# A change to a kernel

A Trainium2 kernel in Tile. Each change is traced through the code before it is run; then its result is given, and at the end why.

## The inputs

From the reference program:

~~~python
D_MODEL = 1024
BATCH = 1
SEQ = 1024
DEPTH = 1
DEC_BATCH = 1
DEC_SEQ = 256
PAST_LEN = 128
N_FGROUPS = 4
FGROUP_DIM = 64
F_WIDTH = N_FGROUPS * FGROUP_DIM
N_HEADS = 6
QK_NOPE_DIM = 128
QK_ROPE_DIM = 64
V_HEAD_DIM = 128
QK_HEAD_DIM = QK_NOPE_DIM + QK_ROPE_DIM
Q_LORA_RANK = 384
KV_LORA_RANK = 256
ATTN_WIDTH = N_HEADS * V_HEAD_DIM
MIX_WIDTH = F_WIDTH + ATTN_WIDTH
IN_WIDTH = F_WIDTH + Q_LORA_RANK + KV_LORA_RANK + QK_ROPE_DIM
D_FF = ((8 * D_MODEL // 3 + 255) // 256) * 256
ROPE_THETA = 10000.0
EPS = 1e-6
Q_BLOCK = 128
SM_SCALE = 1.0 / math.sqrt(QK_HEAD_DIM)
kernel_name = "fnet_mla_parallel_encoder"
_drawn_inputs = setup_inputs
def setup_inputs(seed: int = 0) -> dict:
    key = jax.random.key(seed)
    ks = jax.random.split(key, 16)
    f32 = jnp.float32
    def w(k, shape, fan_in):
        return jax.random.normal(k, shape, f32) * (fan_in ** -0.5)
    def gain(k, shape):
        return 1.0 + 0.02 * jax.random.normal(k, shape, f32)
    return {
        "x_prompt": jax.random.normal(ks[0], (BATCH, SEQ, D_MODEL), f32),
        "x_sample": jax.random.normal(ks[1], (DEC_BATCH, DEC_SEQ, D_MODEL), f32),
        "norm_mix_g": gain(ks[2], (DEPTH, D_MODEL)),
        "w_in": w(ks[3], (DEPTH, D_MODEL, IN_WIDTH), D_MODEL),
        "q_norm_g": gain(ks[4], (DEPTH, Q_LORA_RANK)),
        "w_q_up": w(ks[5], (DEPTH, Q_LORA_RANK, N_HEADS * QK_HEAD_DIM), Q_LORA_RANK),
        "kv_norm_g": gain(ks[6], (DEPTH, KV_LORA_RANK)),
        "w_kv_up": w(ks[7], (DEPTH, KV_LORA_RANK, N_HEADS * (QK_NOPE_DIM + V_HEAD_DIM)), KV_LORA_RANK),
        "w_out": w(ks[8], (DEPTH, MIX_WIDTH, D_MODEL), MIX_WIDTH),
        "norm_ffn_g": gain(ks[9], (DEPTH, D_MODEL)),
        "w_gate": w(ks[10], (DEPTH, D_MODEL, D_FF), D_MODEL),
        "w_up": w(ks[11], (DEPTH, D_MODEL, D_FF), D_MODEL),
        "w_down": w(ks[12], (DEPTH, D_FF, D_MODEL), D_FF),
        "final_norm_g": gain(ks[13], (D_MODEL,)),
    }
def setup_inputs(seed=0):
    import zlib
    import numpy as np
    out = dict(_drawn_inputs(seed))
    spreads = {}
    factors = {'norm_mix_g': 6.766,
     'q_norm_g': 8.0,
     'kv_norm_g': 8.0,
     'norm_ffn_g': 4.049,
     'final_norm_g': 2.742}
    for name, (base, spread) in spreads.items():
        noise = np.random.default_rng([zlib.crc32(name.encode()), seed]).standard_normal(out[name].shape)
        drawn = base * np.exp(spread * noise) if base else spread * noise
        out[name] = __import__('jax').numpy.asarray(drawn.astype(out[name].dtype))
    for name, factor in factors.items():
        out[name] = (out[name] * factor).astype(out[name].dtype)
    return out
~~~

## The kernel

This version passes the check below. Parts that the changes do not touch are left out, as marked.

~~~python
import math
from contextlib import ExitStack
import concourse.bass as bass
import concourse.tile as tile
from concourse import mybir
from concourse._compat import with_exitstack
from concourse.masks import make_identity
F32 = mybir.dt.float32
F32R = mybir.dt.float32r
AF = mybir.ActivationFunctionType
ALU = mybir.AluOpType
AX = mybir.AxisListType
P = 128
D = 1024
T = 1280
S0, S1 = 1024, 256
TC = [(0, 512), (512, 512), (1024, 256)]
KD = D // P
FW, QR, KVR, RD, VD = 256, 384, 256, 64, 128
H = 6
KQ, KKV = QR // P, KVR // P
# ... lines 22 to 25 left out
def f(ap):
    return ap.bitcast(F32)
@with_exitstack
def encoder_kernel(ctx, tc, A, out):
# ... lines 30 to 33 left out
                mybir.EngineType.PE,
                mybir.EngineType.Activation,
                mybir.EngineType.DVE,
                mybir.EngineType.Pool,
            }
        )
    )
# ... lines 41 to 47 stand in the diff
        return f"{s}_{uid[0]}"
    def wtile(shape, dt, s="w"):
        return sb.tile(shape, dt, tag="w", bufs=n_w, name=nm(s))
    def vtile(shape, dt, s="v"):
        return sb.tile(shape, dt, tag="s", bufs=n_s, name=nm(s))
    def pair(n, s):
        if n <= 256:
            t = vtile([P, 2, n], F32R, s)
            return (t[:, 0, :], t[:, 1, :])
        return (vtile([P, n], F32R, s), vtile([P, n], F32R, s))
# ... lines 58 to 64 stand in the diff
        return vtile(shape, F32, "araw")
    def bank(n=512, s="mm"):
        return ps.tile([P, n], F32, tag="mm", bufs=4, name=nm(s))
    def big(s="sc"):
        flip[0] ^= 1
        return ps.tile([P, 1024], F32, tag=f"sc{flip[0]}", bufs=1, name=nm(s))
    def act_copy(o, i, scale=None):
        if scale is None:
            nc.scalar.activation(o, i, AF.Copy)
        else:
            nc.scalar.activation(o, i, AF.Copy, scale=scale)
    def sub_lo(eng, o, i, hi):
        eng.tensor_tensor(o, i, f(hi), op=ALU.subtract)
# ... lines 78 to 86 stand in the diff
                nc.tensor.matmul(o[:, c], L[a], R[b][:, c], start=first and i == 0 and j == 0, stop=end, skip_group_check=again)
    nc.scalar.preload_act_table_set("natural_log_exp_and_others")
    ident = sb.tile([P, P], F32, name="ident")
    make_identity(nc, ident)
    ones_r = sb.tile([P, P], F32R, name="ones_r")
    nc.vector.memset(f(ones_r), 1.0)
    eps = sb.tile([P, 1], F32, name="eps")
    nc.vector.memset(eps, EPS)
    gains = sb.tile([P, 31], F32, name="gains")
    nc.scalar.dma_start(gains, A["gains"])
    g_mix, g_q, g_kv, g_ffn, g_fin = (
        gains[:, 0:8], gains[:, 8:11], gains[:, 11:13], gains[:, 13:21], gains[:, 21:29],
    )
    alt = sb.tile([P, 2], F32R, name="alt")
    act_copy(alt, gains[:, 29:31])
    rope_cs = vtile([P, 8, 2, 32], F32, "rope_cs")
    dft = pair(256, "dft")
    rcol = sb.tile([P, 10], F32, name="rcol")
    krst, krt, krw = {}, {}, {}
    def wload(src, n):
        r = wraw(n)
        nc.sync.dma_start(r, src)
        return r
    def wsplit(r, n):
        t = wtile([P, 2, n], F32R, "whl")
        act_copy(t[:, 0, :], r)
        sub_lo(nc.gpsimd, t[:, 1, :], r, t[:, 0, :])
        return t
    class Weights:
        def __init__(self, specs):
            self.specs, self.raw, self.hl, self.nl, self.ns, self.end = specs, {}, {}, 0, 0, len(specs)
        def load(self, upto):
            while self.nl < min(upto, self.end):
                src, n = self.specs[self.nl]
                self.raw[self.nl] = wload(src, n)
                self.nl += 1
        def split(self, upto, ahead=2):
            while self.ns < min(upto, len(self.specs)):
                self.load(self.ns + 1)
                self.hl[self.ns] = wsplit(self.raw.pop(self.ns), self.specs[self.ns][1])
                self.ns += 1
                self.load(self.ns + ahead)
        def get(self, i):
            assert i in self.hl, i
            return self.hl[i]
    class Rstd:
        def __init__(self, acc, n, dim):
            self.acc, self.n, self.dim = acc, n, dim
        def pre(self):
# ... lines 136 to 150 stand in the diff
            nc.scalar.activation(r0, a, AF.Exp, scale=-0.5)
            self.t = (b, a, r0)
        def post_op(self, i):
            n = self.n
            b, a, r0 = self.t
            if i == 0:
                self.v = vtile([P, n], F32, "var")
                nc.vector.tensor_scalar(self.v, b[:, :n], 1.0 / self.dim, EPS, op0=ALU.mult, op1=ALU.add)
            elif i == 1:
                nc.vector.tensor_tensor(a, r0, r0, op=ALU.mult)
            elif i == 2:
                nc.vector.scalar_tensor_tensor(a, a, -0.5, self.v, op0=ALU.mult, op1=ALU.mult)
            else:
                self.r = vtile([P, n], F32, "rstd")
                nc.vector.scalar_tensor_tensor(self.r, a, 1.5, r0, op0=ALU.add, op1=ALU.mult)
        def post(self):
            for i in range(4):
                self.post_op(i)
            return self.r
    WA, WB, wa2, wb2, wr = [None] * KD, [None] * KD, [None], [None], {}
    X, xr, xacc = {}, {}, {}
    def load_w(k):
        wr[k] = wraw(960)
        for c0, c1 in ((0, 512), (512, 960)) if k == 0 else ((0, 960),):
            nc.sync.dma_start(wr[k][:, c0:c1], A["w_in"][k * P : (k + 1) * P, c0:c1])
            if c0 == 0 and k < 2:
                load_x(0, k)
    def split_w(k, part):
        if part == 0:
            if k % 2 == 0:
                wa2[0] = wtile([P, 2, 2, 512], F32R, "wA")
            t = WA[k] = wa2[0][:, k % 2]
            r = wr[k][:, 0:512]
        else:
            if k % 2 == 0:
                wb2[0] = wtile([P, 2, 2, 448], F32R, "wB")
# ... lines 187 to 189 left out
        act_copy(t[:, 0, :], r, scale=g)
        nc.vector.scalar_tensor_tensor(t[:, 1, :], r, g, f(t[:, 0, :]), op0=ALU.mult, op1=ALU.subtract)
    def load_x(t, k):
        t0, n = TC[t]
        xr[t, k] = araw([P, n])
        nc.sync.dma_start(xr[t, k], A["x"][k * P : (k + 1) * P, t0 : t0 + n])
    def split_x(t, k, eng):
        n = TC[t][1]
        r = xr.pop((t, k))
        x = pair(n, "x")
# ... lines 200 to 214 left out
    rb, aout, raws, cacc, CN, U = {}, {}, {}, {}, {}, {}
# ... lines 216 to 231 left out
        rb[t] = xch[t].post()
# ... lines 233 to 265 left out
    def proj_U(t, j):
        b = bank()
        for k in range(KD):
            w = WB[k]
            L = sl(X[t, k], j * P, (j + 1) * P)
            mm3(b[:, :320], L, (w[:, 0, 128:448], w[:, 1, 128:448]), k == 0, k == KD - 1)
        ub[t, j] = b
    def evac_U(t, j):
# ... lines 274 to 287 left out
        src = b[:, 256:320].rearrange("p (a b) -> p a b", a=2)
        nc.vector.tensor_scalar(krw[t][:, j], src, r, None, op0=ALU.mult)
    def rope_k(t):
# ... lines 291 to 294 left out
        ca, sa = tmp([P, nj, 2, 32]), tmp([P, nj, 2, 32])
# ... lines 296 to 306 left out
    def fold_U(q, eng):
        a, b, c, d = (UQ[i] for i in range(4))
        if q == 0:
            for n, (x, y, op) in enumerate(
                ((a, d, ALU.add), (b, c, ALU.add), (a, d, ALU.subtract), (c, b, ALU.subtract))
            ):
                FU[n] = vtile([P, 512], F32, "fu")
                eng.tensor_tensor(FU[n], x, y, op=op)
            return
        i, op = (q - 1) // 2 * 2, ALU.add if q % 2 else ALU.subtract
        x, y = (a, c) if i == 0 else (b, d)
        e = vtile([P, 512], F32, "eu")
        eng.tensor_tensor(e, FU[i], FU[i + 1], op=op)
        eng.tensor_tensor(e[0:1, 0:256], x[0:1, 0:256], y[0:1, 0:256], op=op)
        if q % 2:
            eu2[0] = wtile([P, 2, 2, 512], F32R, "E")
        t = eu2[0][:, (q - 1) % 2]
        o = EU[q - 1] = (t[:, 0, :], t[:, 1, :])
        eng.tensor_copy(o[0], e)
        sub_lo(eng, o[1], e, o[0])
    def rcols(t):
        t0, n = TC[t]
        b = bank()
        nj = n // P
        for j in range(nj):
            nc.tensor.transpose(b[:, 32 * j : 32 * j + 32], rb[t][0:32, j * P : (j + 1) * P], ident[0:32, 0:32])
# ... lines 333 to 335 left out
    wkv = [(A["wkv"][:, 1024 * p : 1024 * (p + 1)], 1024) for p in range(3)]
    wspec = wkv[:1]
    ikv = [0]
    iq = len(wspec)
    wspec += [(A["wq"][:, 768 * i : min(768 * (i + 1), 3456)], min(768, 3456 - 768 * i)) for i in range(5)]
    ib = len(wspec)
    wspec += [(A["basis"][n * P : (n + 1) * P, :], 1024) for n in range(2)] + [(A["basis_s"], 512)]
# ... lines 343 to 349 stand in the diff
    W.end = idn
    def kr_transpose(t):
        t0, n = TC[t]
        b = bank()
        for j in range(n // P):
            src = krt[t][:, j].rearrange("p a c -> p (a c)")
            nc.tensor.transpose(b[:, j * P : (j + 1) * P], src, ident)
        krst[t] = vtile([P, n], F32R, "krst")
        act_copy(krst[t][0:64, :], b[0:64, :n])
        h = tmp([P, n], F32R)
        act_copy(h[64:128, :], b[64:128, :n])
        nc.vector.tensor_tensor(krst[t][64:128, :], b[64:128, :n], f(h[64:128, :]), op=ALU.subtract)
    def late_consts():
        nc.sync.dma_start(rope_cs.rearrange("p a b c -> p (a b c)"), A["rope"])
        d = tmp([P, 256])
        nc.sync.dma_start(d, A["dft"])
        act_copy(dft[0], d)
# ... lines 367 to 369 left out
    dummy = vtile([P, 512], F32R, "dummy")
    nc.vector.memset(f(dummy), 1.0)
    warm = bank()
    for i in range(9):
        nc.tensor.matmul(warm, ones_r, dummy, start=i == 0, stop=i == 8)
# ... lines 375 to 475 left out
    def q_rope(r, t):
        t0, n = TC[t]
        c0 = t0 if t < 2 else 0
        b = bank()
        for k in range(KQ):
            mm3(b[:, :n], wq_piece(r, (k * P, (k + 1) * P)), CN[t, k], k == 0, k == KQ - 1)
        s = vtile([P, n], F32, "qs")
        nc.vector.tensor_tensor(s, b[:, :n], rope_c[:, c0 : c0 + n], op=ALU.mult)
        w = vtile([P, n], F32, "qw")
        for lo, hi in ((slice(0, 64), slice(64, 128)), (slice(64, 128), slice(0, 64))):
            nc.vector.tensor_tensor(w[lo, :], b[hi, :n], rope_s[hi, c0 : c0 + n], op=ALU.mult)
        nc.gpsimd.tensor_tensor(s, s, w, op=ALU.add)
        nc.sync.dma_start(qd[r, t, 1], s)
    def q_nope(t, h):
        t0, n = TC[t]
        b = bank()
        for k in range(KQ):
            mm3(b[:, :n], wq_piece(3 + h, (k * P, (k + 1) * P)), CN[t, k], k == 0, k == KQ - 1)
        s = tmp([P, n])
        act_copy(s, b[:, :n])
        nc.scalar.dma_start(qd[h, t, 0], s)
    mixd = {}
    for c in range(8):
        for t, (t0, n) in enumerate(TC):
            mixd[c, t] = dr.tile([P, n], F32, name=f"mix{c}_{t}")
    def store_mix(c, t, s):
        nc.gpsimd.dma_start(mixd[c, t], s)
    def channel_dft(c, half, lo_hl, hi_hl, tl):
        Dc, Ds = sl(dft, 0, 128), sl(dft, 128, 256)
        s = bank()
        if half == 512:
            ab = big()
# ... lines 508 to 515 stand in the diff
        y = [tmp([P, half]) for _ in range(2)]
        act_copy(y[0][:, 0:1], a[:, 0:1])
        act_copy(y[1][:, 0:1], s[:, 0:1])
        def put(i, o, k0, k1, step):
            ks = slice(k0, k1, step)
            n = abs(k1 - k0)
            op = ALU.add if i else ALU.subtract
            nc.vector.tensor_tensor(y[i][:, o : o + n], a[:, ks], bs[:, ks], op=op)
        if len(tl) == 2:
            put(0, 1, 1, 257, 1)
            put(0, 257, 511, 256, -1)
            put(1, 1, 511, 255, -1)
            put(1, 257, 1, 256, 1)
            for i, t in enumerate(tl):
                store_mix(c, t, y[i])
        else:
            put(0, 1, 1, half, 1)
            put(1, 1, half - 1, 0, -1)
            for i in range(2):
                fresh.append((mixd[c, tl[0]][:, i * half : (i + 1) * half], y[i]))
    rd = {(h, t): dr.tile([1, TC[t][1]], F32, name=f"rs{h}_{t}") for h in range(H) for t in range(3)}
# ... lines 537 to 544 left out
    def kproj(h, t, now=True):
        t0, n = TC[t]
        w = W.get(ikv[h // 2])
# ... lines 548 to 555 left out
    def vproj(hp, t, j, now=True):
# ... lines 557 to 559 left out
        for kk in range(KKV):
            L = sl(CN[t, KQ + kk], j * P, (j + 1) * P)
            o = 512 + kk * 256
            mm3(b[:, :256], L, (w[:, 0, o : o + 256], w[:, 1, o : o + 256]), kk == 0, kk == KKV - 1)
        for a in range(2):
# ... lines 565 to 567 left out
            v, src = sl(Vt[h, t], j * P, (j + 1) * P), b[:, a * P : (a + 1) * P]
# ... lines 569 to 603 left out
    class Block:
# ... lines 605 to 638 left out
        def exp(self, i):
            b, w = self.sc.pop(i)
            if i == 0:
                self.sums = sb.tile([P, 4, 2], F32, tag="sm", bufs=4, name=nm("sm"))
            sm = self.sums[:, i, :]
            self.done += 1
            if not self.moved:
                if i % 2 == 0:
                    make = wtile if w > 256 else vtile
# ... lines 648 to 652 left out
                self.parts = [wtile([P, 2, 8, 4, 32], F32, "P") for _ in range(2)]
            src = b.rearrange("p (k c j) -> p k c j", c=4, j=32)
# ... lines 655 to 659 left out
        def inverse(self):
            r = sb.tile([P, 4], F32, tag="rs", bufs=4, name=nm("rs"))
            q = self.nq
            if self.moved:
                nc.vector.tensor_tensor(r[:, :q], self.sums[:, :q, 0], self.sums[:, :q, 1], op=ALU.add)
                nc.vector.reciprocal(r[:, :q], r[:, :q])
            else:
                nc.vector.reciprocal(r[:, :q], self.sums[:, :q, 0])
            nc.sync.dma_start(rd[self.h, self.t].rearrange("o (q p) -> p (o q)", p=P), r[:, :q])
        def spread(self):
            self.r = vtile([P, self.n], F32, "r")
            nc.sync.dma_start(self.r, rd[self.h, self.t].broadcast_to([P, self.n]))
        def move(self, a):
            if a % 2 == 0:
                self.Y.append(wtile([P, 2, 8, 4, 32], F32, "Y"))
            for c in range(4):
                nc.sync.dma_start(
                    self.Y[a // 2][32 * c : 32 * c + 32, a % 2], self.parts[c // 2][32 * a : 32 * a + 32, c % 2]
                )
        def squares(self, kp):
            o = wraw(1024)
            for a in range(2):
                src = self.Y[a][:, :, 2 * kp : 2 * kp + 2].rearrange("p a k q i -> p (k q) a i")
                dst = o.rearrange("p (k a i) -> p k a i", a=4, i=32)[:, :, 2 * a : 2 * a + 2, :]
                nc.vector.transpose(dst, src)
            return o[:, 0:512], o[:, 512:1024]
        def trans(self, kc):
            b = bank()
            for j in range(self.nq):
                nc.tensor.transpose(b[:, j * P : (j + 1) * P], self.P[j][:, kc * P : (kc + 1) * P], ident)
            return b[:, : self.n]
        def pv(self, kc, pt):
            if self.acc is None:
# ... lines 693 to 699 stand in the diff
                if (self.h, self.t) in KEPT:
                    o = MX[2 + self.h, self.t] = pair(self.n, "mx")
                    act_copy(o[0], s)
                    sub_lo(nc.vector, o[1], s, o[0])
                else:
                    fresh.append((mixd[2 + self.h, self.t], s))
    blocks = [Block(h, t) for h in range(H) for t in range(3)]
    S = [(n, i) for n, b in enumerate(blocks) for i in range(b.nq)]
    V = [(b, kp) for b in blocks for kp in range(b.nk // 2)]
    extra = {}
    first = {}
    for s, (n, i) in enumerate(S):
        first.setdefault(n, s)
    def at(s, fn):
        extra.setdefault(s, []).append(fn)
    for n, b in enumerate(blocks):
        if n + 1 < len(blocks):
            nx = blocks[n + 1]
            at(max(first[n] - QL, 0), lambda nx=nx: qload(nx.h, nx.t))
            for i in range(2):
                at(first[n + 1] - 2 - QS + i, lambda nx=nx, i=i: qsplit(nx.h, nx.t, i))
        if b.t == 1 and b.h % 2 == 0 and b.h + 2 < H:
            at(first[n], lambda h=b.h: W.load(ikv[h // 2 + 1] + 1))
            at(first[n] + 6, lambda h=b.h: W.split(ikv[h // 2 + 1] + 1, 0))
        if b.t == 1:
            h = b.h + 1
            if h < H:
                fl = [lambda h=h, t=t: kproj(h, t, False) for t in range(3)]
                if h % 2 == 0:
                    fl += [lambda h=h, t=t, j=j: vproj(h // 2, t, j, False) for t in range(3) for j in range(TC[t][1] // P)]
                for k, fn in enumerate(fl):
                    at(first[n] + k * 6 // len(fl), fn)
# ... lines 732 to 744 left out
        for _ in range(min(k, len(moves))):
            b, a = moves.pop(0)
            b.move(a)
    def step(cur, more=()):
        nonlocal pend, prev, turned, count
        new, turned, pop, room = list(turned), [], None, 1
        count += 1
        full, last = False, None
        heads, short[:] = short[:], []
        while V and room > 0:
# ... lines 755 to 757 left out
            if b.moved and b.ready is not None and count >= b.ready:
                pop = V.pop(0)
# ... lines 760 to 771 left out
        for pt, (b, kc, src) in zip(pts, new):
# ... lines 773 to 776 left out
        for pt, (b, kc, src) in zip(pts, new):
# ... lines 778 to 781 left out
        if prev is not None:
            last = blocks[prev[0]]
# ... lines 784 to 789 left out
        for b, kc, pt in pend:
# ... lines 791 to 864 left out
    R, Rh = [], {}
    for c in range(2):
        r = big()
        for j in range(2):
            w = W.get(ib + j)
            for q in range(4):
                qs = slice(q * 256, (q + 1) * 256)
                L = sl(EU[q], j * 256 + c * P, j * 256 + (c + 1) * P)
# ... lines 873 to 882 left out
        for hf in range(2):
            Rh[c, hf] = pair(512, "R")
            src = r[:, hf * 512 : (hf + 1) * 512].rearrange("p (a k) -> p a k", a=2)
# ... lines 886 to 892 left out
    for c in range(2):
        for n in range(2):
            L = sl(U[n], c * P, (c + 1) * P)
# ... lines 896 to 912 left out
    Ha, Hb, HV, hacc, HN = {}, {}, {}, {}, {}
    hd = [dr.tile([P, 1024], F32, name=f"hd{m}") for m in range(8)]
    hd2 = dr.tile([P, 8, 256], F32, name="hd2")
    def hview(m, t):
        if (m, t) in HV:
            return HV[m, t]
        if t < 2:
            return Ha[m // 2][:, m % 2, t * 512 : (t + 1) * 512]
        return Hb[0][:, m, :]
    def square_sum(acc, m, t):
        n = TC[t][1]
        if m == 0:
            acc[t] = vtile([P, n], F32, "hacc")
            nc.scalar.activation(acc[t], hview(m, t), AF.Square)
        else:
            q = tmp([P, n])
            nc.scalar.activation(q, hview(m, t), AF.Square)
            nc.gpsimd.tensor_tensor(acc[t], acc[t], q, op=ALU.add)
    xres = {}
    def load_res(m, t):
        t0, n = TC[t]
        xres[m, t] = araw([P, n])
        nc.sync.dma_start(xres[m, t], A["x"][m * P : (m + 1) * P, t0 : t0 + n])
    def out_proj(w, m, t):
        n = TC[t][1]
        b = bank()
        for c in range(8):
            mm3(b[:, :n], (w[:, 0, c * P : (c + 1) * P], w[:, 1, c * P : (c + 1) * P]), MX[c, t], c == 0, c == 7)
        if t == 0 and m % 2 == 0:
            Ha[m // 2] = wtile([P, 2, 1024], F32, "h")
        elif t == 2 and m == 0:
            Hb[0] = wtile([P, 8, 256], F32, "hb")
        nc.vector.tensor_tensor(hview(m, t), b[:, :n], xres.pop((m, t)), op=ALU.add)
        square_sum(hacc, m, t)
        if t == 1:
# ... lines 948 to 979 stand in the diff
        load_res(m + 1, 0) if m < 7 else load_res(0, 1)
        out_proj(W.get(io + m), m, 0)
        step(None)
        mload(m, 1) if m < 7 else None
        mload(m, 2) if m < 7 else None
        if m:
            msplit(m - 1, 1, nc.vector)
            msplit(m - 1, 2, nc.vector)
# ... lines 988 to 1024 stand in the diff
        if q < 2 * NB and q not in raws2:
            src = A["w_up" if q % 2 else "w_gate"]
            raws2[q] = [wload(src[f_ * P : (f_ + 1) * P, :], 1024) for f_ in (q // 2 * 2, q // 2 * 2 + 1)]
    def prep(upto):
        while done[0] < min(upto, len(seq)):
            n = done[0]
            fp, k, name = seq[n]
# ... lines 1032 to 1074 stand in the diff
        gate = state[fp, 0]
        fa, fb = 2 * fp, 2 * fp + 1
        add = lambda o, x, y: nc.vector.tensor_tensor(o, x, y, op=ALU.add)
        def finish(key, dst):
            if k == 0:
                nc.scalar.activation(st[key], st[key], AF.Silu)
            else:
                put(dst, st[key], gate[key])
        if name == "A11":
# ... lines 1084 to 1104 stand in the diff
        elif name == "S3":
            block_product(st["Y"], L, B["T3"], True, True)
            add(st["22"], st["22"], st["Y"])
            finish("22", ad[fb, 1])
        elif name == "S4":
            block_product(st["Z"], L, B["B22"], False, True)
            add(st["12"], st["21"], st["Z"])
            finish("12", ad[fa, 1])
        elif name == "A22":
# ... lines 1114 to 1145 stand in the diff
            for t in range(2):
                araws[f_, t] = araw([P, 512])
                nc.sync.dma_start(araws[f_, t], ad[f_, t])
        araws[2 * fp, 2] = araw([P, 512])
        nc.sync.dma_start(araws[2 * fp, 2], ad2[fp])
    def split_a(fp, t):
        for f_ in (2 * fp, 2 * fp + 1)[: 2 if t < 2 else 1]:
            o = split(pair(512, "at"), araws.pop((f_, t)), nc.vector)
            if t < 2:
                AT[f_, t] = o
            else:
                AT[f_, 2], AT[f_ + 1, 2] = sl(o, 0, 256), sl(o, 256, 512)
    def down(fps, m, t):
        o = bank()[:, : TC[t][1]]
        fs = [f_ for fp in fps for f_ in (2 * fp, 2 * fp + 1)]
# ... lines 1161 to 1190 stand in the diff
        k = len(ms)
        o = vtile([P, k, n], F32, "o")
        for i, m in enumerate(ms):
            g = g_fin[:, m : m + 1]
            if on_pool:
                nc.gpsimd.tensor_tensor(o[:, i], hg[t, m], fch[t].r, op=ALU.mult)
            else:
                nc.vector.scalar_tensor_tensor(o[:, i], hview(m, t), g, fch[t].r, op0=ALU.mult, op1=ALU.mult)
        nc.sync.dma_start(out[ms[0] * P : (ms[-1] + 1) * P, t0 : t0 + n].rearrange("(k p) n -> p k n", p=P), o)
    def scale_h(t, m):
        hg[t, m] = vtile([P, TC[t][1]], F32, "hg")
        act_copy(hg[t, m], hview(m, t), scale=g_fin[:, m : m + 1])
# ... lines 1203 to 1246 stand in the diff
    out_norm(2, (2, 3))
    out_norm(2, (4,))
    out_norm(2, (7,), True)
def _order():
    import numpy as np
    a = np.arange(256)
    b = np.concatenate([[256], np.arange(511, 256, -1)])
    return np.concatenate([a, b, a + 512, b + 512])
def _layout(inputs):
# ... lines 1256 to 1272 left out
    w_out = g("w_out")[0].reshape(8, 128, 8, 128).transpose(2, 1, 0, 3).reshape(1024, 1024)
# ... lines 1274 to 1295 left out
    c1, s1 = cs[:, 0].T, cs[:, 1].T
# ... lines 1297 to 1306 left out
def kernel(**inputs):
# ... lines 1308 to 1312 left out
    A = {
# ... lines 1314 to 1324 left out
~~~

## The check

Each version is built for the chip and then run in the instruction-level simulator with its race detector on. The run must end, and the outputs must be finite and agree with the reference within bounds. A version can fail by a data race, a semaphore race, a deadlock, NaN or inf, wrong values, a read of memory that it has not written, or a refusal by the build. The simulator fills memory that was never written with NaN and refuses most reads of bytes that still belong to an earlier tile. Tile gives a tile its slot at its first write; tiles of one tag take their slots in the order in which the code first writes them, while other ready work may be reordered; a deadlock over slots is found when the kernel is built. The race detector takes semaphore waits and drains, with what follows from them, as order. Queue order serves between TensorE's matmuls and transposes, except in the row-tile case below; on another engine it does not order a compute instruction's write after an earlier compute instruction's read, whatever the distance. It also counts as data races, when nothing orders them, two engines on one PSUM bank and 32-partition quadrant, reads included; two matmuls from different row tiles of one tiling mode into one bank and quadrant; and two Pool instructions in which different Q7 cores both read or both write the same 16 partitions, the cores being counted from each operand's start partition. A wait on an engine's compute instruction covers its earlier compute instructions. Most reads of SBUF or PSUM bytes last written under another tensor's name are refused, padding included.

## Change 1, to the kernel above

~~~diff
--- before.py
+++ after.py
@@ -41,7 +41,7 @@
     sb = ctx.enter_context(tc.tile_pool(name="sb", bufs=1))
     ps = ctx.enter_context(tc.tile_pool(name="ps", bufs=1, space=bass.MemoryType.PSUM))
     dr = ctx.enter_context(tc.tile_pool(name="dr", bufs=1, space=bass.MemoryType.DRAM))
-    n_w, n_s = 9, 61
+    n_w, n_s = 9, 60
     uid, flip = [0], [0]
     def nm(s):
         uid[0] += 1
@@ -58,7 +58,7 @@
     def sl(hl, a, b):
         return (hl[0][:, a:b], hl[1][:, a:b])
     def tmp(shape, dt=F32, s="tmp"):
-        return sb.tile(shape, dt, tag="tmp", bufs=4, name=nm(s))
+        return sb.tile(shape, dt, tag="tmp", bufs=5, name=nm(s))
     def wraw(n):
         return sb.tile([P, n], F32, tag="wraw", bufs=4, name=nm("wraw"))
     def araw(shape):
@@ -78,9 +78,9 @@
     def split_ps(hl, src):
         act_copy(hl[0], src)
         sub_lo(nc.vector, hl[1], src, hl[0])
-    def mm3(o, L, R, first, last, again=False):
+    def mm3(o, L, R, first, last, again=False, whole=False):
         n = o.shape[-1]
-        parts = [slice(0, 256), slice(256, 512)] if n == 512 else [slice(0, n)]
+        parts = [slice(0, 256), slice(256, 512)] if n == 512 and not whole else [slice(0, n)]
         for i, (a, b) in enumerate(((0, 0), (0, 1), (1, 0))):
             for j, c in enumerate(parts):
                 end = last and i == 2 and j == len(parts) - 1
@@ -136,15 +136,19 @@
             self.hl = pair(self.n, "ssq")
             act_copy(self.hl[0], self.acc)
             sub_lo(nc.vector, self.hl[1], self.acc, self.hl[0])
-        def mid(self):
+        def sum(self, b):
             n = self.n
-            b = bank()
             if isinstance(self.acc, list):
                 for i, q in enumerate(self.acc):
                     nc.tensor.matmul(b[:, :n], f(ones_r), q, start=i == 0, stop=i == len(self.acc) - 1)
             else:
                 nc.tensor.matmul(b[:, :n], ones_r, self.hl[0], start=True, stop=False)
                 nc.tensor.matmul(b[:, :n], ones_r, self.hl[1], start=False, stop=True)
+        def mid(self, b=None):
+            n = self.n
+            if b is None:
+                b = bank()
+                self.sum(b)
             a = vtile([P, n], F32, "ln")
             nc.scalar.activation(a, b[:, :n], AF.Ln, bias=eps, scale=1.0 / self.dim)
             r0 = vtile([P, n], F32, "r0")
@@ -343,7 +347,7 @@
     ikv += [len(wspec), len(wspec) + 1]
     wspec += wkv[1:]
     io = len(wspec)
-    wspec += [(A["w_out"][m * P : (m + 1) * P, :], 1024) for m in range(8)] * 3
+    wspec += [(A["w_out"][m * P : (m + 1) * P, :], 1024) for m in range(8)] * 2
     idn = len(wspec)
     wspec += [(A["w_down"][ff * P : (ff + 1) * P, :], 1024) for ff in range(NF)]
     W = Weights(wspec)
@@ -508,8 +512,8 @@
             a, b = ab[:, 0:512], ab[:, 512:1024]
         else:
             a, b = bank(), bank()
-        mm3(a[:, :half], Dc, lo_hl, True, True)
-        mm3(b[:, :half], Ds, hi_hl, True, True)
+        mm3(a[:, :half], Dc, lo_hl, True, True, whole=True)
+        mm3(b[:, :half], Ds, hi_hl, True, True, whole=True)
         mm3(s[:, 0:2], Dc, sl(hi_hl, 0, 2), True, True)
         bs = tmp([P, half])
         act_copy(bs, b[:, :half])
@@ -693,7 +697,7 @@
                 self.acc = bank()
             kt, j = (kc // 4, kc % 4) if self.t < 2 else (2, kc)
             v = Vt[self.h, kt]
-            mm3(self.acc[:, : self.n], sl(v, j * P, (j + 1) * P), pt, kc == 0, kc == self.nk - 1)
+            mm3(self.acc[:, : self.n], sl(v, j * P, (j + 1) * P), pt, kc == 0, kc == self.nk - 1, whole=True)
             if kc == self.nk - 1:
                 s = tmp([P, self.n])
                 nc.vector.tensor_tensor(s, self.acc[:, : self.n], self.r, op=ALU.mult)
@@ -948,32 +952,30 @@
             nc.sync.dma_start(hd[m], Ha[m // 2][:, m % 2, :])
         elif t == 2 and m == 7:
             nc.sync.dma_start(hd2, Hb[0])
-    hch, C0 = {}, {}
-    def scaled(m, t, make):
-        c = make([P, TC[t][1]], F32, "c")
+    hch = {}
+    def scaled(o, m, t):
         g = g_ffn[:, m : m + 1]
-        nc.vector.scalar_tensor_tensor(c, hview(m, t), g, hch[t].r, op0=ALU.mult, op1=ALU.mult)
-        return c
+        nc.vector.scalar_tensor_tensor(o, hview(m, t), g, hch[t].r, op0=ALU.mult, op1=ALU.mult)
     def split(o, c, eng):
         act_copy(o[0], c)
         sub_lo(eng, o[1], c, o[0])
         return o
     B = {k: [None] * 4 for k in ("B11", "B21", "B22", "T1", "T2", "T3", "T4")}
-    tt = {}
-    def combos(j):
-        ca, cb = scaled(j, 1, vtile), scaled(j + 4, 1, vtile)
-        s1, s2, s3, s4 = (vtile([P, 512], F32, "ts") for _ in range(4))
-        c0, c1 = C0.pop(j), C0.pop(j + 4)
-        nc.vector.tensor_tensor(s1, ca, c0, op=ALU.subtract)
-        nc.vector.tensor_tensor(s2, cb, s1, op=ALU.subtract)
-        nc.vector.tensor_tensor(s3, cb, ca, op=ALU.subtract)
-        nc.vector.tensor_tensor(s4, c1, s2, op=ALU.subtract)
-        if j % 2 == 0:
-            for k in ("T3", "T4"):
-                tt[k] = wtile([P, 2, 2, 512], F32R, "tt")
-        for i, (k, c) in enumerate((("T2", s2), ("T1", s1), ("T3", s3), ("B22", cb), ("T4", s4))):
-            o = (tt[k][:, j % 2, 0], tt[k][:, j % 2, 1]) if k in tt else pair(512, "b")
-            B[k][j] = split(o, c, nc.gpsimd if k == "B22" else nc.vector)
+    C0 = {}
+    def low(c):
+        return (vtile([P, 512], F32R, "b"), c)
+    def split_block(k, eng):
+        for o in B[k]:
+            split(o, f(o[1]), eng)
+    def chunk0(m):
+        C0[m] = vtile([P, 512], F32R, "b")
+        scaled(f(C0[m]), m, 0)
+        B["B21" if m > 3 else "B11"][m % 4] = split(pair(512, "b"), f(C0[m]), nc.gpsimd if m > 3 else nc.vector)
+    def plain2(m):
+        g = g_ffn[:, m : m + 1]
+        o = HN[m, 2] = pair(256, "hn")
+        act_copy(o[0], hview(m, 2), scale=g)
+        nc.vector.scalar_tensor_tensor(o[1], hview(m, 2), g, f(o[0]), op0=ALU.mult, op1=ALU.subtract)
     load_res(0, 0)
     for m in range(8):
         W.split(io + m + 2)
@@ -988,37 +990,34 @@
     assert not V and not pend
     hch[0] = Rstd(hacc[0], 512, D)
     hch[0].pre()
-    for m in range(8):
-        W.split(io + 8 + m + 2)
-        load_res(m + 1, 1) if m < 7 else load_res(0, 2)
-        out_proj(W.get(io + 8 + m), m, 1)
+    for m in range(10):
+        W.split(min(io + 8 + m + 2, idn))
+        if m < 8:
+            load_res(m + 1, 1) if m < 7 else None
+            out_proj(W.get(io + 8 + m), m, 1)
+        if m == 7:
+            hch[1] = Rstd(hacc[1], 512, D)
+            hch[1].pre()
+        if m > 0 and m < 9:
+            load_res(m - 1, 2)
+        if m == 9:
+            hch[1].mid()
+        if m > 1:
+            out_proj(W.get(io + 6 + m), m - 2, 2)
+            plain2(m - 2)
         if m == 0:
             hch[0].mid()
             hch[0].post()
         elif m < 5:
-            for k in (m - 1, m + 3):
-                C0[k] = scaled(k, 0, vtile)
-            for k in (m - 1, m + 3):
-                B["B11" if k < 4 else "B21"][k % 4] = split(pair(512, "b"), C0[k], nc.vector if k < 4 else nc.gpsimd)
-    hch[1] = Rstd(hacc[1], 512, D)
-    hch[1].pre()
-    for m in range(8):
-        W.split(min(io + 16 + m + 2, idn))
-        load_res(m + 1, 2) if m < 7 else None
-        out_proj(W.get(io + 16 + m), m, 2)
-        if m == 0:
-            hch[1].mid()
-            hch[1].post()
-        elif m in (2, 4, 6):
-            combos(m // 2 - 1)
-    hch[2] = Rstd(hacc[2], 256, D)
-    hch[2].pre()
+            chunk0(m - 1)
+            chunk0(m + 3)
     NB = NF // 2
     ad = {(f_, t): dr.tile([P, 512], F32, name=f"a{f_}_{t}") for f_ in range(NF) for t in range(2)}
     ad2 = [dr.tile([P, 512], F32, name=f"b{fp}") for fp in range(NB)]
-    NAMES = ("A11", "S2", "S1", "A12", "S3", "S4", "A21", "A22")
-    LATE = ("S2", "S1", "S3", "S4", "A21", "A22")
-    seq = [(0, k, n) for n in ("A11", "A12") for k in (0, 1)] + [(0, k, n) for k in (0, 1) for n in LATE]
+    FIRST = ("A11", "A12", "A21", "A22")
+    LATE = ("S2", "S1", "S3", "S4", "A22")
+    NAMES = ("A11", "A21", "S2", "S1", "A12", "S3", "S4", "A22")
+    seq = [(0, k, n) for n in FIRST + LATE for k in (0, 1)]
     seq += [(fp, k, n) for fp in range(1, NB) for k in (0, 1) for n in NAMES]
     raws2, piece, sums, done = {}, {}, {}, [0]
     def load_pair(q):
@@ -1032,43 +1031,53 @@
             q = 2 * fp + k
             load_pair(q)
             ra, rb = raws2[q]
-            blocks2 = {"A11": ra[:, :512], "A12": ra[:, 512:], "A21": rb[:, :512], "A22": rb[:, 512:]}
-            def made(x, y, op):
-                s = tmp([P, 512])
-                nc.vector.tensor_tensor(s, x, y, op=op)
-                return s
+            blk = {"A11": ra[:, :512], "A12": ra[:, 512:], "A21": rb[:, :512], "A22": rb[:, 512:]}
+            blk |= {"S3": blk["A11"], "S1": blk["A21"], "S4": blk["A12"], "S2": sums.get(q)}
+            eng = nc.vector if fp else nc.gpsimd
+            def made(o, x, y, op):
+                eng.tensor_tensor(blk[o], blk[x], blk[y], op=op)
             if name == "S2":
-                sums["S1"] = made(blocks2["A21"], blocks2["A22"], ALU.add)
-                sums["S2"] = made(sums["S1"], blocks2["A11"], ALU.subtract)
-            elif name == "S3":
-                sums["S3"] = made(blocks2["A11"], blocks2["A21"], ALU.subtract)
+                made("S3", "A11", "A21", ALU.subtract)
+                made("S1", "A21", "A22", ALU.add)
+                blk["S2"] = sums[q] = tmp([P, 512])
+                made("S2", "A22", "S3", ALU.subtract)
             elif name == "S4":
-                sums["S4"] = made(blocks2["A12"], sums["S2"], ALU.subtract)
-            src = blocks2[name] if name in blocks2 else sums[name]
+                made("S4", "A12", "S2", ALU.subtract)
             if n % 2 == 0:
                 piece["tile"] = wtile([P, 2, 2, 512], F32R, "wo")
             o = piece["tile"][:, n % 2]
-            piece[n] = split((o[:, 0], o[:, 1]), src, nc.gpsimd)
+            piece[n] = split((o[:, 0], o[:, 1]), blk[name], nc.gpsimd)
             done[0] += 1
-            if name == "A22":
+            if name == "A22" and (fp or n > 8):
                 load_pair(q + 2)
     state = {}
     def block_product(o, L, R, first, last, again=None):
         for j in range(4):
             ks = slice(j * P, (j + 1) * P)
             mm3(o, (L[0][:, ks], L[1][:, ks]), R[j], first and j == 0, last and j == 3, not first if again is None else again)
-    def rest(st, name, L):
-        if name not in ("A11", "A12", "A21", "A22"):
+    def rest(n):
+        fp, k, name = seq[n]
+        if name not in FIRST:
             return
-        if "G" not in st:
+        st, L = state[fp, k], piece[n]
+        if name == "A11":
             st["G"] = bank()
         i, h = int(name[1]) - 1, int(name[2]) - 1
         R = [HN[4 * h + j, 2] for j in range(4)]
         block_product(st["G"][:, i * 256 : (i + 1) * 256], L, R, name == "A11", i == 1 or h == 1, i == 1)
+        if name == "A22":
+            g = st["2"] = tmp([P, 2, 256])
+            r = hch[2].r.rearrange("p (o n) -> p o n", o=1).broadcast_to([P, 2, 256])
+            nc.vector.tensor_tensor(g, st["G"].rearrange("p (o n) -> p o n", o=2), r, op=ALU.mult)
+            g = st["2"] = g.rearrange("p o n -> p (o n)")
+            if k == 0:
+                nc.scalar.activation(g, g, AF.Silu)
+            else:
+                put(ad2[fp], g, state[fp, 0]["2"])
     def put(dst, o, g):
         nc.vector.tensor_tensor(g, g, o, op=ALU.mult)
         nc.sync.dma_start(dst, g)
-    def run(n, chunk2=True):
+    def run(n):
         fp, k, name = seq[n]
         L = piece[n]
         st = state.setdefault((fp, k), {})
@@ -1084,21 +1093,27 @@
             xy = big()
             st["X"], st["Y"] = xy[:, :512], xy[:, 512:]
             block_product(st["X"], L, B["B11"], True, True)
-            st["12"] = vtile([P, 512], F32, "c12")
+            if fp:
+                e = wtile([P, 4, 512], F32, "e")
+                st["12"], st["21"], st["22"], st["11"] = (e[:, i] for i in range(4))
+            else:
+                st["12"] = tmp([P, 512])
             act_copy(st["12"], st["X"])
         elif name == "S2":
             block_product(st["Y"], L, B["T2"], True, True)
-            st["21"] = vtile([P, 512], F32, "c21")
+            if not fp:
+                e = wtile([P, 2, 512], F32, "e")
+                st["21"], st["22"] = (e[:, i] for i in range(2))
             add(st["21"], st["12"], st["Y"])
         elif name == "S1":
             st["Z"] = bank()
             block_product(st["Z"], L, B["T1"], True, True)
-            st["22"] = vtile([P, 512], F32, "c22")
             add(st["22"], st["21"], st["Z"])
         elif name == "A12":
             block_product(st["X"], L, B["B21"], False, True)
             if k == 0:
-                st["11"] = vtile([P, 512], F32, "c11")
+                if not fp:
+                    st["11"] = tmp([P, 512])
                 nc.scalar.activation(st["11"], st["X"], AF.Silu)
             else:
                 put(ad[fa, 0], st["X"], gate["11"])
@@ -1114,32 +1129,58 @@
             block_product(st["Y"], L, B["T4"], False, True)
             add(st["21"], st["21"], st["Y"])
             finish("21", ad[fb, 0])
-        if chunk2:
-            rest(st, name, L)
-            if name == "A22":
-                if k == 0:
-                    st["2"] = vtile([P, 512], F32, "g2")
-                    nc.scalar.activation(st["2"], st["G"], AF.Silu)
-                else:
-                    put(ad2[fp], st["G"], gate["2"])
     load_pair(0)
     load_pair(1)
     prep(4)
-    combos(3)
-    run(0, False)
-    run(1, False)
+    run(0)
+    run(1)
+    hch[1].post()
+    for j in range(4):
+        B["T3"][j], B["B22"][j] = low(vtile([P, 512], F32R, "b")), low(vtile([P, 512], F32R, "b"))
+        scaled(f(B["T3"][j][1]), j, 1)
+        scaled(f(B["B22"][j][1]), j + 4, 1)
+    hch[2] = Rstd(hacc[2], 256, D)
+    hch[2].pre()
+    run(2)
     hch[2].mid()
+    prep(8)
+    def combine(o, x, y):
+        nc.vector.tensor_tensor(f(o), f(x), f(y), op=ALU.subtract)
+    t4 = wtile([P, 4, 512], F32R, "t4")
+    for j in range(4):
+        ca, cb = B["T3"][j][1], B["B22"][j][1]
+        B["T1"][j] = low(C0.pop(j))
+        combine(B["T1"][j][1], ca, B["T1"][j][1])
+        B["T2"][j] = low(vtile([P, 512], F32R, "b"))
+        combine(B["T2"][j][1], cb, B["T1"][j][1])
+        B["T4"][j] = (t4[:, j], C0.pop(j + 4))
+        combine(B["T4"][j][1], B["T4"][j][1], B["T2"][j][1])
+    split_block("T2", nc.vector)
+    run(3)
     hch[2].post()
-    for m in range(8):
-        HN[m, 2] = split(pair(256, "hn"), scaled(m, 2, tmp), nc.gpsimd if m % 2 else nc.vector)
-    run(2, False)
-    run(3, False)
-    prep(8)
-    for n in (0, 2, 1, 3):
-        rest(state[0, n % 2], seq[n][2], piece[n])
-    for n in range(4, len(seq)):
+    rest(0)
+    rest(2)
+    split_block("T1", nc.vector)
+    rest(1)
+    rest(3)
+    prep(10)
+    for j in range(4):
+        combine(B["T3"][j][1], B["B22"][j][1], B["T3"][j][1])
+    for n in range(4, 8):
+        rest(n)
+    prep(14)
+    split_block("T3", nc.vector)
+    run(8)
+    run(9)
+    split_block("B22", nc.vector)
+    run(10)
+    run(11)
+    split_block("T4", nc.vector)
+    for n in range(12, len(seq)):
         prep(n + 6)
         run(n)
+        if seq[n][0]:
+            rest(n)
     AT, araws = {}, {}
     def load_a(fp):
         for f_ in (2 * fp, 2 * fp + 1):
@@ -1161,30 +1202,55 @@
         for f_ in fs:
             w = W.get(idn + f_)
             mm3(o, (w[:, 0, m * P : (m + 1) * P], w[:, 1, m * P : (m + 1) * P]), AT[f_, t], f_ == fs[0], f_ == fs[-1])
-        nc.vector.tensor_tensor(hview(m, t), hview(m, t), o, op=ALU.add)
+        if fs[0] == 0:
+            if t < 2:
+                HV[m, t] = vtile([P, 512], F32, "h2")
+            elif m % 2 == 0:
+                h2 = vtile([P, 2, 256], F32, "h2")
+                HV[m, 2], HV[m + 1, 2] = h2[:, 0], h2[:, 1]
+            if m % 2:
+                act_copy(HV[m, t], o)
+            else:
+                nc.vector.tensor_copy(HV[m, t], o)
+        else:
+            nc.vector.tensor_tensor(hview(m, t), hview(m, t), o, op=ALU.add)
+    hres = {}
+    def load_h(m):
+        for t in range(2):
+            hres[m, t] = araw([P, 512])
+            nc.sync.dma_start(hres[m, t], hd[m][:, t * 512 : (t + 1) * 512])
+        hres[m, 2] = araw([P, 256])
+        nc.sync.dma_start(hres[m, 2], hd2[:, m, :])
+    def add_res(m):
+        for t in range(3):
+            nc.gpsimd.tensor_tensor(HV[m, t], HV[m, t], hres.pop((m, t)), op=ALU.add)
+    LAST = (NB - 3, NB - 2, NB - 1)
     load_a(0)
     for t in range(3):
         split_a(0, t)
-    for t in range(2):
-        for m in range(8):
-            HV[m, t] = vtile([P, 512], F32, "h2")
-            nc.sync.dma_start(HV[m, t], hd[m][:, t * 512 : (t + 1) * 512])
-    for m in range(0, 8, 2):
-        h2 = vtile([P, 2, 256], F32, "h2")
-        nc.sync.dma_start(h2, hd2[:, m : m + 2, :])
-        HV[m, 2], HV[m + 1, 2] = h2[:, 0], h2[:, 1]
     W.end = len(wspec)
     W.split(idn + 2)
     load_a(1)
-    for fp in range(NB - 2):
+    for fp in range(LAST[0]):
+        final = fp == LAST[0] - 1
         for t in range(3):
             split_a(fp + 1, t)
+            if final and t:
+                split_a(fp + 1 + t, 0)
             for m in range(8):
                 down((fp,), m, t)
                 if t == 0 and m == 2:
                     W.split(idn + 2 * fp + 4)
-                if t == 1 and m == 0:
+                if m == 0 and (t == 0 if final else t == 1):
                     load_a(fp + 2)
+                if m == 1 and t == 1 and final:
+                    load_a(fp + 3)
+                if final and t == 1 and m == 5 or final and t == 2 and m == 2:
+                    W.split(idn + 2 * fp + 4 + 2 * t)
+                if t == 1 and m == 4:
+                    load_h(fp)
+                if t == 0 and m == 0 and 0 < fp:
+                    add_res(fp - 1)
     fch, facc, hg = {}, {}, {}
     def out_norm(t, ms, on_pool=False):
         t0, n = TC[t]
@@ -1203,44 +1269,53 @@
     def end_chunk(t):
         fch[t] = Rstd(facc[t], TC[t][1], D)
         fch[t].pre()
-    fps = (NB - 2, NB - 1)
-    for t in range(3):
-        split_a(NB - 1, t)
-    W.split(len(wspec))
+    add_res(LAST[0] - 1)
     for m in range(8):
-        down(fps, m, 0)
+        down(LAST, m, 0)
+        if m in (1, 4):
+            split_a(LAST[1 + m // 4], 1)
         square_sum(facc, m, 0)
     end_chunk(0)
+    split_a(LAST[1], 2)
     for m in range(8):
-        down(fps, m, 1)
+        down(LAST, m, 1)
         square_sum(facc, m, 1)
+        if m == 1:
+            fch[0].mid()
         if m == 2:
-            fch[0].mid()
-        if m > 2 and m < 7:
-            fch[0].post_op(m - 3)
+            fch[0].post()
+            split_a(LAST[2], 2)
+            for k in range(4, 8):
+                scale_h(0, k)
+        if 2 < m < 7:
+            out_norm(0, (m - 3,))
+            out_norm(0, (m + 1,), True)
     end_chunk(1)
-    for m in range(4, 8):
-        scale_h(0, m)
-    for m in range(4):
-        out_norm(0, (m,))
-        out_norm(0, (m + 4,), True)
-    sq = []
+    sq, b2 = [], None
     for m in range(8):
-        down(fps, m, 2)
+        down(LAST, m, 2)
         sq.append(vtile([P, 256], F32, "sq"))
         nc.scalar.activation(sq[m], hview(m, 2), AF.Square)
         if m == 1:
             fch[1].mid()
+        if m == 2:
             fch[1].post()
             for k in range(4, 8):
                 scale_h(1, k)
-        if m > 3:
-            out_norm(1, (m,), True)
-            out_norm(1, (m - 4,))
-    fch[2] = Rstd(sq, 256, D)
-    fch[2].mid()
-    for m in range(5, 8):
-        scale_h(2, m)
+            b2 = bank()
+        if 2 < m < 7:
+            out_norm(1, (m - 3,))
+            out_norm(1, (m + 1,), True)
+        if m > 1:
+            for i in ((0, 1) if m == 2 else (m - 1,)):
+                nc.tensor.matmul(b2[:, :256], f(ones_r), sq[i], start=i == 0, stop=False)
+        if m == 6:
+            for k in (5, 6):
+                scale_h(2, k)
+    nc.tensor.matmul(b2[:, :256], f(ones_r), sq[7], start=False, stop=True)
+    fch[2] = Rstd(None, 256, D)
+    fch[2].mid(b2)
+    scale_h(2, 7)
     fch[2].post()
     out_norm(2, (5, 6), True)
     out_norm(2, (0, 1))
~~~

### Trace

1. Hunks in order.
- Tag "s" goes from 61 to 60 slots and tag "tmp" from 4 to 5.
- `mm3` gains `whole`. It is used in `channel_dft` and `pv`.
- `Rstd.mid` is divided into `sum` and `mid(b)`.
- The `w_out` specs are listed twice, not three times.
- `scaled` writes into a given tile. `combos` gives way to `low`, `split_block`, `chunk0` and `plain2`.
- The second out-projection loop runs 10 trips and merges chunks 1 and 2.
- `seq`/`NAMES` are reordered, and `prep` forms its sums in place in the "wraw" tiles.
- `rest` scales by `hch[2].r`. `run` takes its "12/21/22/11" tiles from tags w and tmp.
- The residual is read back late through `load_h`/`add_res`. The last three pairs go together, and `b2` accumulates the final square sum.

2. Space. One "s" slot is 2 KiB (`[P, 512]` F32) and one tmp slot is 2 KiB. The trade is 61+4 against 60+5, so the sum stays the same. New shapes: `e` is 4*512*4 = 8 KiB, like `whl`; `t4` is 8 KiB; tmp `[P, 2, 256]` is 2 KiB. Nothing grows.

3. `whole=True`: does one matmul over 512 columns still fit a bank? 512 fp32 is 2 KiB, which is one bank. `parts` has one entry, so start falls on i=0 and stop on i=2. This closes.

4. Weights in the ten-trip loop. Trip m=2 splits up to io+12 and reads io+10 for chunk 1 and `W.get(io + 6 + m)` = io+8 for chunk 2, output 0, which matches row block 0 of the second listing. Trip 9 reads io+15 for m=7. The split cap `idn` = io+16 covers both. Tag w at m=2: 4 `Ha`, weights io+8..io+11, and `Hb` make 9 of 9. At m=3, io+12 takes the slot of io+8, whose last reader was in trip 2. It fits exactly.

5. Tag "s" at m=7 of that loop: MX chunk 1 is 8*2 = 16 and MX chunk 2 is 8. `chunk0` has made 8 chunks of 3 tiles, 24. `HN` 0..4 is 5, `hacc` 2, residuals 2, `ssq` 2. The total is 59, then chunk 1 of MX is released. This peak stays inside 60.

6. In-place sums in `prep`. S3 = A11 - A21 goes over A11, S1 = A21 + A22 over A21, S2 = A22 - S3 = S1 - A11 into a tmp, and S4 = A12 - S2 over A12. A11 and A21 are split before S2 in both `FIRST` and `NAMES`, and A12 is split before S4. The values are right.

7. Combination algebra. `ca` and `cb` sit in the low tiles of T3 and B22. T1 = ca - c0, T2 = cb - T1, T4 = c1 - T2, T3 = cb - ca. Each split overwrites the low tile only after its readers: T2 is split after T4 is combined, and B22 after T3. The formulas equal the removed ones.

8. `rest`: G is W times (h*g) without the normaliser, then multiplied by `hch[2].r` per token column. That commutes with the product, so values agree. For fp >= 1 the order is A11, A21, ..., A12. A21 writes columns 256:512 with no start; the bank's bits there were cleared by A11's start, so it overwrites, and A12 still adds to columns 0:256. The Trainium skill's PSUM page describes just that flag behaviour. How the group check treats A12 after A21's stop is not printed.

9. PSUM banks, tag mm. `hch[2]`'s bank is released by post before `rest(0)`. In pair 0, two G banks are released before two Z banks are needed. For later pairs there are one G and one Z. Four suffice.

10. Tag tmp in pair 0: "12" for k=0 and k=1, "11" until `run(3)`, then two "2" tiles, then two S2 sums once the "2" tiles are stored. The peak is at most 5.

11. Which "s" tiles stay live through the whole FFN, since pairs 1..10 read them all again?
- `B11` and `B21`: `pair(512, "b")` for 4 entries each, 8 + 8 = 16.
- `T1`: low tiles are the former `C0[0..3]`, high tiles come from `low`, 8.
- `T2`: 8. `T3`: 8. `B22`: 8.
- `T4`: `(t4[:, j], C0.pop(j + 4))`; the high halves are in tag w and the low ones in s, 4.

The sum is 52. By creation: 24 from `chunk0`, 16 from the T3/B22 loop, 8 for T2, 4 high tiles for T1. That is again 52.

12. `HN[m, 2] = pair(256, "hn")` gives one slot each, 8 tiles. `R = [HN[4 * h + j, 2] ...]` reads them at every A11, A12, A21 and A22 of every pair, so they stay live. That makes 60.

13. `hch[2].r` is `vtile([P, n], F32, "rstd")`, also tag s. `rest` reads it at every A22: `r = hch[2].r.rearrange(...)`. In the removed code the normaliser was folded into HN, so r died once HN was made; here it must outlive the last pair. That makes 61, against `n_s` = 60.

14. Could one of them be released before the last is written? The last first-writes in tag s are the high tiles in `split_block("B22", nc.vector)`. Before it stand 16 + 8 + 8 + 8 + 4 low B22 + 4 low T4 = 48, with HN 8 and r 1: 57. The four `act_copy(o[0], c)` writes need slots 58, 59, 60 and 61. All 57 have readers further on: B11 at n=18, B21, T1, T2 and T3 in pair 1, HN and r at pair 1's A11 and A22. Pair 1 comes after `run(14)`, which reads B22. The fourth high tile waits for a release that comes only from instructions behind it. No free slot is hidden elsewhere, since `ssq`, `ln`, `r0`, `var` and `hacc` only add to the count if alive.

15. Remaining places. `down` for fs[0] == 0 writes HV before `add_res`. Weights in the last stretch number 8 of 9 slots. `b2` starts at i=0 and stops with sq[7]. None shows a failure met earlier.

16. Weighing: the algebra and w, tmp and PSUM counts hold, but tag "s" needs 61 simultaneous tiles in 60 slots on every schedule. The forecast is a slot deadlock found when the kernel is built, at the last high tile of B22.

Verdict before the run: it deadlocks (chance of passing: 4 in 100).

### Result

The version deadlocked.

~~~text
DeadlockException: Deadlock detected!
Tile wraw_1481_7707 (needed by I-7708, InstDMACopy from kernel.py::108) is waiting for a slot of tag 'wraw' of pool 'sb' (bufs=4); all of that tag's slots are held by wraw_1416_7216, wraw_1417_7218, wraw_1418_7220, wraw_1419_7222.
Tile b_1443_7315 (needed by I-7635, InstActivation from kernel.py::73) is waiting for a slot of tag 's' of pool 'sb' (bufs=60); all of that tag's slots are held by b_1330_6476, b_1331_6478, b_1332_6479, b_1333_6482, b_1334_6484, b_1335_6485, b_1346_6583, b_1347_6585, b_1348_6586, b_1349_6589, b_1350_6591, b_1351_6592, b_1361_6690, b_1362_6692, b_1363_6693, b_1364_6696, b_1365_6698, b_1366_6699, b_1376_6797, b_1377_6799, b_1378_6800, b_1379_6803, b_1380_6805, b_1381_6806, b_1428_7294, b_1429_7295, b_1430_7296, b_1431_7297, b_1432_7300, b_1433_7301, b_1434_7302, b_1435_7303, b_1436_7306, b_1437_ [cut]
If the tiles on a line above must be live at the same time, raise bufs= for their tag or give some of them another tag.
  line 1393, in kernel: with tile.TileContext(nc) as tc:
~~~

## Trying a fix

Steps 13 and 14 found this fault: I-7635, the `act_copy` of `split`, wants b_1443, the sixteenth tile counted from b_1428 and so B22's last high half, while all 60 "s" slots are held (list cut). The separate wraw_1481 line is likely a consequence. `hch[2].r` must outlive the last pair outside "s".

~~~diff
--- before.py
+++ after.py
@@ -1159,4 +1159,7 @@
     run(3)
     hch[2].post()
+    rkeep = wtile([P, 256], F32, "rkeep")
+    nc.vector.tensor_copy(rkeep, hch[2].r)
+    hch[2].r = rkeep
     rest(0)
     rest(2)
~~~

The copy lets the rstd tile go, so B and HN fill exactly 60 "s" slots. In tag "w", a later pair then holds `t4`, the copy, four pieces and two `e` tiles: 8 of 9. No space is added. Risks: `prep(10)` puts both S2 sums before the two "2" tiles, so "tmp" depends on Pool reaching S4 early, though the message shows no tmp waiter; and the down projection has not been scheduled yet and may hide another slot fault. Chance of passing: 74 in 100.

The patched version was refused by the build.

~~~text
DOES NOT COMPILE: [INTERNAL_ERROR] [NCC_INLA001] Unhandled exception with message: === BIR verification failed ===
Reason: Instruction output is consumed by FP32r matmult I-7581 but is not rounded to FP32r
Instruction: I-7369
Opcode: TensorTensor
Instruction Source: (TensorTensor: I-7369)Source Kernel "kernel:"File "kernel.py",line 1148
Output index: 0
Argument AP:
Access Pattern: [[512,128],[1,512]]
Offset: 0
Memory Location: {b_1453_7367}@SB<0,3392>(128x2048)#Internal DebugInfo: <b_1453_7367||[128, 512]>
[cut]
~~~

### A second try, on top of the first

The first fault is gone: the schedule completes, and the build now refuses what the deadlock hid. I-7369 is `combine` for T2, j = 0. It writes b_1453 through `f(o)`, unrounded, and FP32r matmul I-7581 reads that same tile as a low half. The later `sub_lo` rewrites it rounded, but the build still counts the first writer. T1, T3, T4 and B22 do the same through `low`, `chunk0` and `scaled(f(...))`. A repair must keep full values in F32 tiles apart from both halves. Putting both T4 halves in two "w" tiles makes room: after T1 and T3 are split, "s" holds 44 + 4 + 4 + 4 = 56 with HN, and r makes 57. T4 must be split before B22 to release its values. `rkeep` is then unneeded.

~~~diff
--- before.py
+++ after.py
@@ -963,13 +963,11 @@
     B = {k: [None] * 4 for k in ("B11", "B21", "B22", "T1", "T2", "T3", "T4")}
     C0 = {}
-    def low(c):
-        return (vtile([P, 512], F32R, "b"), c)
-    def split_block(k, eng):
-        for o in B[k]:
-            split(o, f(o[1]), eng)
+    def split_block(k, eng, o=None):
+        for j in range(4):
+            B[k][j] = split(o[j] if o else pair(512, "b"), B[k][j], eng)
     def chunk0(m):
-        C0[m] = vtile([P, 512], F32R, "b")
-        scaled(f(C0[m]), m, 0)
-        B["B21" if m > 3 else "B11"][m % 4] = split(pair(512, "b"), f(C0[m]), nc.gpsimd if m > 3 else nc.vector)
+        C0[m] = vtile([P, 512], F32, "c")
+        scaled(C0[m], m, 0)
+        B["B21" if m > 3 else "B11"][m % 4] = split(pair(512, "b"), C0[m], nc.gpsimd if m > 3 else nc.vector)
     def plain2(m):
         g = g_ffn[:, m : m + 1]
@@ -1137,7 +1135,7 @@
     hch[1].post()
     for j in range(4):
-        B["T3"][j], B["B22"][j] = low(vtile([P, 512], F32R, "b")), low(vtile([P, 512], F32R, "b"))
-        scaled(f(B["T3"][j][1]), j, 1)
-        scaled(f(B["B22"][j][1]), j + 4, 1)
+        B["T3"][j], B["B22"][j] = vtile([P, 512], F32, "c"), vtile([P, 512], F32, "c")
+        scaled(B["T3"][j], j, 1)
+        scaled(B["B22"][j], j + 4, 1)
     hch[2] = Rstd(hacc[2], 256, D)
     hch[2].pre()
@@ -1146,20 +1144,16 @@
     prep(8)
     def combine(o, x, y):
-        nc.vector.tensor_tensor(f(o), f(x), f(y), op=ALU.subtract)
-    t4 = wtile([P, 4, 512], F32R, "t4")
+        nc.vector.tensor_tensor(o, x, y, op=ALU.subtract)
     for j in range(4):
-        ca, cb = B["T3"][j][1], B["B22"][j][1]
-        B["T1"][j] = low(C0.pop(j))
-        combine(B["T1"][j][1], ca, B["T1"][j][1])
-        B["T2"][j] = low(vtile([P, 512], F32R, "b"))
-        combine(B["T2"][j][1], cb, B["T1"][j][1])
-        B["T4"][j] = (t4[:, j], C0.pop(j + 4))
-        combine(B["T4"][j][1], B["T4"][j][1], B["T2"][j][1])
+        ca, cb = B["T3"][j], B["B22"][j]
+        B["T1"][j] = C0.pop(j)
+        combine(B["T1"][j], ca, B["T1"][j])
+        B["T2"][j] = vtile([P, 512], F32, "c")
+        combine(B["T2"][j], cb, B["T1"][j])
+        B["T4"][j] = C0.pop(j + 4)
+        combine(B["T4"][j], B["T4"][j], B["T2"][j])
     split_block("T2", nc.vector)
     run(3)
     hch[2].post()
-    rkeep = wtile([P, 256], F32, "rkeep")
-    nc.vector.tensor_copy(rkeep, hch[2].r)
-    hch[2].r = rkeep
     rest(0)
     rest(2)
@@ -1169,5 +1163,5 @@
     prep(10)
     for j in range(4):
-        combine(B["T3"][j][1], B["B22"][j][1], B["T3"][j][1])
+        combine(B["T3"][j], B["B22"][j], B["T3"][j])
     for n in range(4, 8):
         rest(n)
@@ -1176,8 +1170,9 @@
     run(8)
     run(9)
+    t4 = [wtile([P, 2, 2, 512], F32R, "t4") for _ in range(2)]
+    split_block("T4", nc.vector, [(t4[j // 2][:, j % 2, 0], t4[j // 2][:, j % 2, 1]) for j in range(4)])
     split_block("B22", nc.vector)
     run(10)
     run(11)
-    split_block("T4", nc.vector)
     for n in range(12, len(seq)):
         prep(n + 6)
~~~

Every half that an FP32r matmul reads is now written only with F32R outputs. In "s" the T3 split peaks at 58 and B22 ends at 57 of 60; in "w" two T4 tiles, four pieces and two `e` tiles make 8 of 9, so no space is added. Values keep the same arithmetic. What remains is a race or wrong value that no run has reached, and the "tmp" order around the S2 sums, though that one has scheduled before. Chance of passing: 80 in 100.

The patched version passed the check.

The pass confirms that the slot shortage and the refused writers are both gone, in the build and the simulator; the patched version was not run on a chip. It cures both faults. It gives up overlaying a full value on its low half, spends a second "w" tile on `T4`, and splits `T4` before `run(10)`. Neither the move nor the new tile was tested alone. The first try says that `hch[2].r` must live outside "s"; that is not needed, since the patched version keeps it in "s". Moving it to tag "w", as the first try did, also ended the shortage.

## Why change 1 failed

The rule that a tile's first write waits for a free slot of its tag comes from the check. Every later pair reads the operands again, so a release that depends on `run(14)` cannot feed a tile which that run itself needs. Before the change the normaliser was folded into `HN`, so its tile could go once `HN` was made, and there was one "s" slot more.

The second fault has its own rule, which the build's message gives: an output that an FP32r matmul consumes must be rounded to FP32r. A later rounded write to the same tile did not satisfy it. The runs bear this out: the build refused the tile while it had both writers, and passed once the full values had F32 tiles of their own. The removed `combos` kept to the rule, since it formed its sums in F32 `vtile`s and split them into separate F32R tiles.

On a chip. The build stops while the instructions are being ordered, so no program exists and nothing reaches a chip.

The trace in hindsight. The forecast was right, by the right cause. Steps 11 to 14 decided it, and step 14 names the very tile in the message.

The trace did not foresee the second fault. Step 7 follows the values through the shared low tile and finds each overwrite late enough, which holds, but it does not ask whether the build accepts an unrounded writer there.

Step 10 is false: "then two S2 sums once the "2" tiles are stored". `prep(10)` stands before `rest(6)` and `rest(7)`, so two "12" tiles, two S2 sums and two "2" tiles make six requests in code order, against "The peak is at most 5". Likely S4's `made`, which needs no slot, is moved ahead and frees a sum; the patched version keeps these lines and passes. Step 16 repeats the error where it says that the tmp count holds.

Step 8 left the group check open; the patched version, which keeps those lines, settles it for the check. Step 5 rested partly on left-out lines about what else tag "s" holds.

To carry over. When a change keeps an operand alive through a long loop, such as a normaliser moved from the inputs to the product, add up every tile of its tag that the next pass of the loop still reads. Compare that sum with `bufs` at the last first write before the loop. When slots are saved by letting a full value share a tile with a matmul operand, check also that every instruction that computes values into that tile gives the rounded type that the matmul needs. The kernel's `memset`s of 1.0 through `f(ones_r)` and `f(dummy)` pass the build, so such a constant is not refused.
